# A change to a kernel

A Trainium2 kernel in raw Bass. Each change is traced through the code before it is run; then its result is given, and at the end why.

## The inputs

From the reference program:

~~~python
D_MODEL = 1024
BATCH = 1
SEQ = 128
DEPTH = 2
DEC_BATCH = 1
DEC_SEQ = 256
PAST_LEN = 128
GRID_W = 64
CHUNK = 128
EPS = 1e-6
A_GROUPS = 8
A_GROUP_DIM = 64
A_WIDTH = A_GROUPS * A_GROUP_DIM
B_HEADS = 8
B_QK_DIM = 64
B_V_DIM = 2 * B_QK_DIM
B_QK_WIDTH = B_HEADS * 2 * B_QK_DIM
B_WIDTH = B_HEADS * B_V_DIM
ROPE_THETA = 10000.0
ROPE_AXIS_DIM = B_QK_DIM // 2
ROPE_FREQS = ROPE_AXIS_DIM // 2
C_GROUPS = 4
C_GROUP_DIM = 128
C_WIDTH = C_GROUPS * C_GROUP_DIM
N_BRANCHES = 3
SPLIT_SIZES = (A_WIDTH, A_WIDTH, B_QK_WIDTH, B_QK_WIDTH, B_WIDTH, C_WIDTH, N_BRANCHES * D_MODEL)
IN_COLS = A_WIDTH * 2 + B_QK_WIDTH * 2 + B_WIDTH + C_WIDTH + N_BRANCHES * D_MODEL
N_EXPERTS = 16
N_EXPERT_GROUPS = 4
EXPERTS_PER_GROUP = N_EXPERTS // N_EXPERT_GROUPS
TOP_K = 2
D_EXPERT = 512
kernel_name = "hybrid_flow_prefix_diffattn_gmlp_fnet_moe"
_drawn_inputs = setup_inputs
def setup_inputs(seed: int = 0) -> dict:
    key = jax.random.key(seed)
    ks = iter(jax.random.split(key, 40))
    f32 = jnp.float32
    def nrm(shape, scale=1.0):
        return jax.random.normal(next(ks), shape, f32) * scale
    D = D_MODEL
    return {
        'x_prompt': nrm((BATCH, SEQ, D)),
        'x_sample': nrm((DEC_BATCH, DEC_SEQ, D)),
        'cache_k': nrm((DEC_BATCH, DEPTH, PAST_LEN, B_HEADS, 2 * B_QK_DIM)),
        'cache_v': nrm((DEC_BATCH, DEPTH, PAST_LEN, B_HEADS, B_V_DIM)),
        'c': nrm((DEC_BATCH, D)),
        'c_ctx': nrm((D,)),
        'w_mod': nrm((DEPTH, D, 6 * D), 0.1 * D ** -0.5),
        'b_mod': nrm((DEPTH, 6 * D), 0.02),
        'norm1_w': 1.0 + nrm((DEPTH, D), 0.02),
        'norm2_w': 1.0 + nrm((DEPTH, D), 0.02),
        'w_in': nrm((DEPTH, D, IN_COLS), D ** -0.5),
        'a_norm_w': 1.0 + nrm((DEPTH, A_WIDTH), 0.02),
        'a_w_s': nrm((DEPTH, A_GROUPS, CHUNK, CHUNK), CHUNK ** -0.5),
        'a_b_s': 1.0 + nrm((DEPTH, A_GROUPS, CHUNK), 0.1),
        'q_norm_w': 1.0 + nrm((DEPTH, B_QK_DIM), 0.02),
        'k_norm_w': 1.0 + nrm((DEPTH, B_QK_DIM), 0.02),
        'lambda_qk': nrm((DEPTH, 4, B_QK_DIM), 0.1),
        'subln_w': 1.0 + nrm((DEPTH, B_V_DIM), 0.02),
        'w_br_a': nrm((DEPTH, A_WIDTH, D), A_WIDTH ** -0.5),
        'w_br_b': nrm((DEPTH, B_WIDTH, D), B_WIDTH ** -0.5),
        'w_br_c': nrm((DEPTH, C_WIDTH, D), C_WIDTH ** -0.5),
        'w_out': nrm((DEPTH, D, D), D ** -0.5),
        'router_w': nrm((D, N_EXPERTS), D ** -0.5),
        'router_b': nrm((N_EXPERTS,), 0.01),
        'w_e_gate': nrm((DEPTH, N_EXPERTS, D, D_EXPERT), D ** -0.5),
        'w_e_up': nrm((DEPTH, N_EXPERTS, D, D_EXPERT), D ** -0.5),
        'w_e_down': nrm((DEPTH, N_EXPERTS, D_EXPERT, D), D_EXPERT ** -0.5),
    }
def setup_inputs(seed=0):
    import zlib
    import numpy as np
    out = dict(_drawn_inputs(seed))
    spreads = {}
    factors = {'cache_k': 3.346,
     'cache_v': 2.938,
     'norm1_w': 2.834,
     'norm2_w': 8.0,
     'a_norm_w': 8.0,
     'a_b_s': 8.0,
     'q_norm_w': 8.0,
     'k_norm_w': 2.8,
     'lambda_qk': 8.0,
     'subln_w': 8.0,
     'router_b': 6.254}
    for name, (base, spread) in spreads.items():
        noise = np.random.default_rng([zlib.crc32(name.encode()), seed]).standard_normal(out[name].shape)
        drawn = base * np.exp(spread * noise) if base else spread * noise
        out[name] = __import__('jax').numpy.asarray(drawn.astype(out[name].dtype))
    for name, factor in factors.items():
        out[name] = (out[name] * factor).astype(out[name].dtype)
    return out
~~~

## The kernel

This version passes the check below. Parts that the changes do not touch are left out, as marked.

~~~python
import math
import concourse.bass as bass
from concourse import mybir
F32 = mybir.dt.float32
F32R = mybir.dt.float32r
I32 = mybir.dt.int32
ACT = mybir.ActivationFunctionType
ALU = mybir.AluOpType
AX = mybir.AxisListType
P = 128
DEPTH = 2
D = 1024
NT = 3
T = NT * P
KD = D // P
W = 512
IN_COLS = 7680
HEADS = 8
MAPS = 2
DQ = 64
EPS = 1e-6
# ... lines 22 to 27 stand in the diff
MOD_FRONT = (0, 1, 2, 3)
MOD_DENSE = (6, 7, 8, 9)
# ... lines 30 to 42 left out
USES = [("in", b, 0, 4) for b in W_IN_ORDER]
# ... lines 44 to 54 left out
def lay_stream():
    chunks, low, counts, dense, moe = [], [], {}, [], []
# ... lines 57 to 64 left out
        for half in range(2):
# ... lines 66 to 101 left out
BR_USES = [u for u, use in enumerate(USES) if use[0] == "br"]
# ... lines 103 to 111 left out
R_YA = R_SV + 4
AUX = R_YA + 4
# ... lines 114 to 129 stand in the diff
    yc_hi=4, yc_ready=4, dft_copied=4,
    qk_sumsq=6, qk_summed=6, qk_meansq=2, qk_root=2, qk_normed=1, rope_ready=1,
# ... lines 132 to 136 left out
    logit_acc=1, logit_copied=1, score_done=1, mask_done=1, slot_acc=1, slot_done=1, flag_ready=1,
# ... lines 138 to 149 left out
SLOT_BASE = 0
def build(nc, io):
    sems = {}
    def sem(name):
        if name not in sems:
            sems[name] = nc.alloc_semaphore(name)
        return sems[name]
    def at(name, l, k):
        return l * PER[name] + CREDIT.get(name, 0) + k
    top = [(nc.sbuf_base + 63) // 64 * 64]
    def place(name, shape, dt, offset=None):
        size = 4 * math.prod(shape[1:])
        if offset is None:
            offset = top[0]
            top[0] += (size + 31) // 32 * 32
        return nc.alloc_sbuf_tensor_at(name, shape, dt, offset=offset)
    def room(size):
        offset = top[0]
        top[0] += size
        return offset
    x = place("x", [P, NT, D], F32)
# ... lines 171 to 177 stand in the diff
    assert 4 * KD * T == 4 * (RING_MOE - RING) * 2 * W
    wxh = place("wxh", [P, RING_MOE, 2, W], F32R, wh_at)
    wxl = place("wxl", [P, RING_MOE, 2, W], F32R, wl_at)
    gbc_at = top[0]
# ... lines 182 to 184 left out
    r_ya, r_yc, r_kc, r_z = room(12288), room(12288), room(8192), room(14336)
    uv = place("uv", [P, NT, 2 * W], F32, r_uv)
    merged = place("merged", [P, NT, D], F32, r_uv)
    xn = place("xn", [P, NT, D], F32, r_uv)
    qk = place("qk", [P, HEADS, 2, NT, P], F32, r_qk)
    ybT = place("ybT", [P, HEADS, 2, T], F32R, r_qk)
    modrow = place("modrow", [P, 2, W], F32, r_vv)
    brow = place("brow", [1, 4, W], F32, r_vv + 4096)
    own = [place("own0", [P, 4, W], F32, r_ya), place("own1", [P, 4, W], F32, r_ya + 8192),
# ... lines 194 to 200 stand in the diff
    gs_last = place("gs_last", [P, NT, W], F32, r_yc + 6144)
    yaT = place("yaT", [P, 2, 4, T], F32R, r_ya)
    ycT = place("ycT", [P, 2, 4, T], F32R, r_yc)
    mT = place("mT", [P, 2, KD, T], F32R, r_ya)
# ... lines 205 to 226 left out
    h2 = place("h2", [P, NT, D], F32, r_qk)
# ... lines 228 to 236 left out
    rt = place("rt", [P, 8, 192], F32, r_z)
    ident = place("ident", [P, P], F32)
    tri = place("tri", [P, 2, P], F32, r_kc + 7168)
# ... lines 240 to 246 stand in the diff
    rank_tri = place("rank_tri", [P, EG, EG], F32)
    sel2 = place("sel2", [P, 2], F32)
    selb = place("selb", [P, 2, P], F32)
    rope0 = place("rope0", [P, 2, 2, P], F32, r_yc + 9216)
# ... lines 251 to 258 stand in the diff
    mcol = place("mcol", [P, 32], F32)
    qkn = place("qkn", [P, 2, MAPS, DQ], F32)
# ... lines 261 to 263 left out
    scl = place("scl", [P, 2, KD, 2], F32)
    shf = place("shf", [P, 2, KD, 2], F32)
# ... lines 266 to 269 left out
    es = place("es", [P, 2, 3, MAPS], F32)
    er = place("er", [P, 3, MAPS], F32)
# ... lines 272 to 278 stand in the diff
    assert top[0] <= nc.sbuf_usable_end, (top[0], nc.sbuf_usable_end)
    ps = nc.alloc_psum_tensor("ps", [P, 8, W], F32)
    h2_rows = nc.dram_tensor("h2_rows", (T, ROW), F32).ap()
# ... lines 282 to 288 left out
    class Chain:
        def __init__(self, eng, name):
            self.eng, self.sem, self.n = eng, nc.alloc_semaphore(name), 0
        def link(self, ins):
            self.n += 1
            ins.then_inc(self.sem, 1)
            self.eng.wait_ge(self.sem, self.n)
# ... lines 296 to 434 left out
    def tensor_program(pe):
# ... lines 436 to 442 left out
        def transpose(out, in_, **kw):
            n = in_.shape[0]
            return pe.transpose(out, in_, ident[0:n, 0:n])
# ... lines 446 to 476 left out
        def gates_before(l, n, g):
            return 2 * GATE_BLOCKS.index((l, n)) + g
# ... lines 479 to 487 left out
        def block_columns(blocks, n):
            i = [m for _, m in blocks].index(n)
            turn_columns(blocks[i][0], n, i % 2, 5, 8 * n)
        def block_gate(blocks, n, g, bank=2):
            i = [m for _, m in blocks].index(n)
            l = blocks[i][0]
            pe.wait_ge(sem("gate_done"), gates_before(l, n, g))
            spread_gate(l, n, i % 2, bank, g)
# ... lines 496 to 506 left out
        for l in range(DEPTH):
            def aux_start(r):
                if r >= 2:
                    pe.wait_ge(sem("aux_free"), at("aux_free", l, r - 1))
                return ps[:, 6 + r % 2, :]
            def norm_round(which, r0, k):
                out = ps[:, 6 + (r0 + k) % 2, :]
                if k < 2:
                    aux_start(r0 + k)
                elif k % 2 == 0:
                    pe.wait_ge(sem("full_even"), at("full_even", l, (which * KD + k) // 2))
                else:
                    pe.wait_ge(sem("full_odd"), at("full_odd", l, (which * KD + k - 1) // 2))
                for t in range(NT):
                    if k == 0:
                        pe.wait_ge(sem("xn_done"), at("xn_done", l, which * NT + t + 1))
                    last = transpose(out[:, t * P:(t + 1) * P], xn[:, t, k * P:(k + 1) * P])
                last.then_inc(sem("aux_ready"), 1)
# ... lines 525 to 529 left out
            pe.wait_ge(sem("col_ready"), at("col_ready", l, 1))
# ... lines 531 to 552 left out
                                    pe.wait_ge(sem("hT_ready"), at("hT_ready", l, k + 1))
# ... lines 554 to 600 left out
                    out_mm(t, 3).then_inc(sem("out_tile"), 1)
                pe.wait_ge(sem("out_tile"), at("out_tile", l, NT))
# ... lines 603 to 607 left out
                    pe.wait_ge(sem("aux_free"), at("aux_free", l, R_DFT))
# ... lines 609 to 640 left out
                    pe.wait_ge(sem("gate_done"), gates_before(l, 4, 1))
                    spread_gate(l, 5, 1, 0, 1)
                elif p == 67:
                    pe.wait_ge(sem("gate_done"), gates_before(l, 5, 2))
# ... lines 645 to 658 left out
                last.then_inc(sem("aux_ready"), 1)
                out = aux_start(R_DFT + 3 * g + 1)
                pe.matmul(out[:, 0:256], f_in[:, 0, c], dft_pr[:, :, :].rearrange("p s n -> p (s n)"),
                          start=True, stop=True).then_inc(sem("aux_ready"), 1)
# ... lines 663 to 667 left out
                last.then_inc(sem("aux_ready"), 1)
# ... lines 669 to 675 left out
                last.then_inc(sem("aux_ready"), 1)
# ... lines 677 to 686 left out
                last.then_inc(sem("aux_ready"), 1)
# ... lines 688 to 694 left out
                last.then_inc(sem("aux_ready"), 1)
# ... lines 696 to 741 left out
            pe.wait_ge(sem("aux_free"), at("aux_free", l, AUX))
# ... lines 743 to 763 left out
            for h in range(HEADS):
# ... lines 765 to 776 left out
                last.then_inc(sem("aux_ready"), 1)
            pump(4)
            for k in range(KD):
# ... lines 780 to 785 left out
                last.then_inc(sem("aux_ready"), 1)
            pump(PAIRS_OUT - 2)
            pe.wait_ge(sem("out_evac"), at("out_evac", l, 1))
            blocks = beside_router(l)
            more = l + 1 < DEPTH
            def part(n, half):
                block_part(blocks, n, half)
            if more:
                part(0, 0)
                part(0, 1)
                part(1, 0)
                part(1, 1)
            else:
# ... lines 799 to 881 stand in the diff
                    last = pe.matmul(out, pick[:, k % 2, t, :], tokens_r[:, t, :], start=t == 0, stop=t == NT - 1)
# ... lines 883 to 933 left out
                pe.wait_ge(sem("gate_done"), gates_before(l, 11, 2))
            def expert(e, k):
# ... lines 936 to 962 left out
                for i in range(4):
                    down_pair(e, HEAD + i + (0 if last else 8), i)
                    if i == 0 and pairs and not last:
# ... lines 966 to 986 stand in the diff
            expert_loop(pe, expert)
# ... lines 988 to 1028 left out
    def scalar_program(act):
        chain = Chain(act, "act_chain")
        link = chain.link
# ... lines 1032 to 1056 left out
        def gate_row(l, n, bank, g):
            act.wait_ge(sem("gate_acc"), 2 * GATE_BLOCKS.index((l, n)) + g + 1)
            act.activation(gbc[:, n // 10, g, (n % 2) * W:(n % 2 + 1) * W], ps[:, bank, :], ACT.Copy
                           ).then_inc(sem("gate_done"), 1)
# ... lines 1061 to 1064 left out
        def block_row(blocks, n):
            i = [m for _, m in blocks].index(n)
            if i >= 2 and blocks[i - 2][1] not in GATES:
                act.wait_ge(sem("col_acc"), COL_BLOCKS.index(blocks[i - 2]) + 1)
            mod_row(*blocks[i], i % 2, i % 2)
# ... lines 1070 to 1077 left out
        for dst, src in first_loads():
# ... lines 1079 to 1087 left out
        for l in range(DEPTH):
# ... lines 1089 to 1124 left out
                act.wait_ge(sem("aux_ready"), at("aux_ready", l, r + 1))
# ... lines 1126 to 1129 left out
                act.wait_ge(sem("aux_ready"), at("aux_ready", l, r0 + k + 1))
                act.wait_ge(sem("col_ready"), at("col_ready", l, which + 1))
                if k > 1:
                    act.wait_ge(sem("hT_ready"), at("hT_ready", l, which * KD + k - 1))
# ... lines 1134 to 1136 left out
                ins.then_inc(sem("full_odd"), 1)
# ... lines 1138 to 1140 left out
                act.activation(hTh[:, k, :], full[:, k % 2, :], ACT.Copy).then_inc(sem("hT_hi"), 1)
            def norm_pair(which, r0, k):
                norm_full(which, r0, k + 1)
                norm_hi(which, k)
                norm_hi(which, k + 1)
# ... lines 1146 to 1150 left out
            def evac(u):
                kind, which, half, _ = USES[u]
                act.wait_ge(sem("pair_used"), use_end(l, u))
                base = bank_of(u)
                src = ps[:, base:base + NT, :]
# ... lines 1156 to 1169 left out
                elif which < 6:
                    s, h0 = (which - 2) // 2, 4 * (which % 2)
                    for t in range(NT):
                        ins = act.activation(qk[:, h0:h0 + 4, s, t, :],
                                             ps[:, base + t, :].rearrange("p (h d) -> p h d", h=4), ACT.Copy)
                    ins.then_inc(sem("in_evac"), 1)
                else:
                    c = (which - 6) * W
                    act.activation(vv[:, :, c:c + W], src, ACT.Copy).then_inc(sem("in_evac"), 1)
            base = DENSE0[l]
# ... lines 1180 to 1194 left out
                               ).then_inc(sem("qk_root"), 1)
            hi_to(6)
# ... lines 1197 to 1205 stand in the diff
            hi_to(10)
            mod_row(l, 7, 1, 7)
# ... lines 1208 to 1379 left out
            blocks = beside_router(l)
            more = l + 1 < DEPTH
# ... lines 1382 to 1384 left out
            for t in range(NT):
# ... lines 1386 to 1429 stand in the diff
                if isinstance(e, int) and e == 0 and q < RING:
                    act.wait_ge(sem("pair_used"), MOE0[l] - (MOE0[l] - 1 - q) % RING)
                elif not (isinstance(e, int) and e == 0 and q < RING_MOE):
# ... lines 1433 to 1446 left out
            def out_hi(k, pair):
                act.wait_ge(sem("pair_used"), pair)
                act.activation(oes[k % 2][:, 0, :].rearrange("p (b n) -> p b n", b=2), ps[:, 4:6, :], ACT.Identity,
                               scale=slot_gate[:, k % 4:k % 4 + 1]).then_inc(sem("out_hi"), 1)
# ... lines 1451 to 1517 left out
    def gpsimd_program(pool):
        def low_parts(first, end):
            for p in range(first, end):
                if LOW[p][0] == "lo_pool":
                    pool.wait_ge(sem("hi_done"), p + 1)
# ... lines 1523 to 1528 stand in the diff
            def fetch_rows(e, k):
                pool.wait_ge(sem("idx_ready"), at("idx_ready", l, 1) + e)
                pool.indirect_dma_start(xg[:, k % 2, :], None, h2_rows[:, :],
                                        bass.IndirectOffsetOnAxis(ap=slot_index[:, k % 4:k % 4 + 1], axis=0),
                                        bounds_check=last_row, oob_is_err=False).then_inc(sem(f"gathered{k % 2}"), 16)
            pool.wait_ge(sem("h2_out"), at("h2_out", l, 16 * (NT + 1)))
            for e in range(NE):
                fetch_rows(e, e)
    def vector_program(dve):
        chain = Chain(dve, "dve_chain")
        link = chain.link
        dve.sem_inc(sem("x_ready"), 1)
        def columns(l, i):
# ... lines 1542 to 1552 left out
            dve.tensor_tensor(scl[:, i, :, :], scl[:, i, :, :], by_group(8 * i), ALU.mult).then_inc(sem("col_ready"), 1)
            dve.wait_ge(sem("col_ready"), at("col_ready", l, 1 + i))
        for l in range(DEPTH):
# ... lines 1556 to 1570 left out
                dve.tensor_scalar(xn[:, t, :], x[:, t, :], st[:, 9 + t:10 + t], None, ALU.mult).then_inc(sem("xn_done"), 1)
            def norm_cols(which, r0):
                def low(j):
                    dve.wait_ge(sem("hT_hi"), at("hT_hi", l, which * KD + j + 1))
                    dve.sem_inc(sem("aux_free"), 1)
                    dve.tensor_tensor(hTl[:, j, :], full[:, j % 2, :], hTh[:, j, :].bitcast(F32), ALU.subtract
                                      ).then_inc(sem("hT_ready"), 1)
                for k in range(0, KD, 2):
                    r = r0 + k
                    dve.wait_ge(sem("aux_ready"), at("aux_ready", l, r + 1))
                    if k:
                        dve.wait_ge(sem("hT_ready"), at("hT_ready", l, which * KD + k - 1))
                    for g, c in ((0, slice(0, P)), (1, slice(P, T))):
                        ins = dve.tensor_scalar(full[:, 0, c], aux(r)[:, c], scl[:, which, k, g:g + 1],
                                                shf[:, which, k, g:g + 1], ALU.mult, ALU.add)
                    ins.then_inc(sem("full_even"), 1)
                    if k:
                        low(k - 1)
                    low(k)
                low(KD - 1)
# ... lines 1591 to 1593 left out
                                  ).then_inc(sem("aux_free"), 1)
                dve.wait_ge(sem("aux_free"), at("aux_free", l, r + 1))
# ... lines 1596 to 1635 left out
            def turned(s):
# ... lines 1637 to 1640 left out
                for t in range(NT):
# ... lines 1642 to 1650 left out
                    else:
                        for j in range(2):
                            src = v.rearrange("p h (a j c) -> p h a j c", j=2, c=16)[:, :, :, 1 - j, :]
                            dst = ropetmp[:, :, :].rearrange("p h (a j c) -> p h a j c", j=2, c=16)[:, :, :, j, :]
                            sn = rope[:, s, t - 1, 1, :].rearrange("p (a j c) -> p a j c", j=2, c=16)[:, :, j, :]
                            ins = dve.tensor_tensor(dst, src, sn.unsqueeze(1).to_broadcast([P, HEADS, 4, 16]), ALU.mult)
# ... lines 1657 to 1661 left out
                        ins = dve.tensor_tensor(v, v, ropetmp[:, :, :], ALU.add)
                        if s == 1 and t == NT - 1:
                            ins.then_inc(sem("qk_normed"), 1)
                        else:
                            link(ins)
                    yield
            def some(steps, n):
# ... lines 1669 to 1678 stand in the diff
                r = R_DFT + 3 * g
                dve.wait_ge(sem("aux_ready"), at("aux_ready", l, r + 1))
                if g:
                    dve.wait_ge(sem("aux_ready"), at("aux_ready", l, r))
                dve.tensor_copy(spec[:, :, P:T], aux(r).rearrange("p (s n) -> p s n", s=2)
                                ).then_inc(sem("aux_free"), 1)
                dve.wait_ge(sem("aux_ready"), at("aux_ready", l, r + 2))
                dve.tensor_copy(spec[:, :, 0:P], aux(r + 1)[:, 0:256].rearrange("p (s n) -> p s n", s=2)
                                ).then_inc(sem("aux_free"), 1)
                dve.wait_ge(sem("aux_free"), at("aux_free", l, r + 2))
                dve.sem_inc(sem("dft_copied"), 1)
# ... lines 1690 to 1698 left out
            for i in range(2):
                r = R_WS + i
                dve.wait_ge(sem("aux_ready"), at("aux_ready", l, r + 1))
                dve.tensor_copy(wsT[:, 4 * i:4 * i + 4, :], aux(r).rearrange("p (g n) -> p g n", g=4)
                                ).then_inc(sem("aux_free"), 1)
# ... lines 1704 to 1709 left out
            for t in range(NT):
                ins = dve.scalar_tensor_tensor(uv[:, t, W:2 * W], uv[:, t, W:2 * W], st[:, 9 + t:10 + t],
# ... lines 1712 to 1715 left out
            for i in range(4):
                r = R_SV + i
                dve.wait_ge(sem("aux_ready"), at("aux_ready", l, r + 1))
                for j in range(2):
                    g = 2 * i + j
                    u = uv[:, :, g * 64:(g + 1) * 64]
                    ins = dve.scalar_tensor_tensor(u, aux(r)[:, j * 192:(j + 1) * 192].rearrange("p (t c) -> p t c", t=NT),
                                                   scol[:, 16 + g:17 + g], u, ALU.add, ALU.mult)
                ins.then_inc(sem("aux_free"), 1)
            dve.wait_ge(sem("aux_free"), at("aux_free", l, R_SV + 4))
# ... lines 1726 to 1803 left out
                                         ALU.mult, ALU.subtract).then_inc(sem("aux_free"), 1)
                dve.wait_ge(sem("aux_free"), at("aux_free", l, r + 1))
# ... lines 1806 to 1810 left out
                                         ALU.mult, ALU.subtract).then_inc(sem("aux_free"), 1)
                dve.wait_ge(sem("aux_free"), at("aux_free", l, r + 1))
# ... lines 1813 to 1820 left out
            def add_out(half, t):
                c = slice(half * W, (half + 1) * W)
                ins = dve.tensor_tensor(gs[:, t, :], ps[:, 3 * half + t, :], gbc[:, 0, min(t, 1), c], ALU.mult)
                if t == NT - 1:
                    ins.then_inc(sem("out_evac"), 1)
                    dve.wait_ge(sem("out_evac"), at("out_evac", l, 1 + half))
                else:
                    link(ins)
                dve.tensor_tensor(x[:, t, c], x[:, t, c], gs[:, t, :], ALU.add).then_inc(sem(("x_half", "x_mid")[half]), 1)
# ... lines 1830 to 1835 left out
            dve.wait_ge(sem("out_tile"), at("out_tile", l, 1))
# ... lines 1837 to 1839 left out
            dve.wait_ge(sem("out_tile"), at("out_tile", l, 2))
            add_out(1, 1)
            tile_mean(NT + 1)
            dve.wait_ge(sem("out_tile"), at("out_tile", l, 3))
            add_out(1, 2)
# ... lines 1845 to 1851 stand in the diff
            link(dve.tensor_tensor(sb.rearrange("p (t e) -> p t e", t=NT), s_r[:, :, :],
                                   rb[:, :].unsqueeze(1).to_broadcast([P, NT, NE]), ALU.add))
# ... lines 1854 to 1865 left out
            link(dve.tensor_scalar(selv, rank, 2.0, None, ALU.is_lt))
            link(dve.tensor_tensor(wgt, selv, sb, ALU.mult))
# ... lines 1868 to 1874 stand in the diff
            link(dve.tensor_tensor(wgt, s_r[:, :, :].rearrange("p t e -> p (t e)"), m48, ALU.mult))
            link(dve.tensor_reduce(den[:, 0:3], wgt.rearrange("p (t e) -> p t e", t=NT), AX.X, ALU.add))
            link(dve.reciprocal(den[:, 3:6], den[:, 0:3]))
            dve.tensor_tensor(gate[:, :, :], wgt.rearrange("p (t e) -> p t e", t=NT),
# ... lines 1879 to 1888 stand in the diff
                if q % PAIRS_EXPERT in POOL_Q:
                    return
                dve.wait_ge(sem("hi_done"), used_at(l, e, q))
                dve.tensor_tensor(wxl[:, q % RING_MOE, :, :], raw[:, expert_chunk(l, 0, q)[0], :, :],
                                  wxh[:, q % RING_MOE, :, :].bitcast(F32), ALU.subtract).then_inc(sem("lo_dve"), 1)
            def make_pick(e, k):
                for t in range(NT):
                    ins = dve.tensor_scalar(pick[:, k % 2, t, :], iota[:, 0:P], slot[:, t, bass.ds(e, 1)], None, ALU.is_equal)
                ins.then_inc(sem("pick_ready"), 1)
            def slot_rows(e, k, out):
                dve.wait_ge(sem("idx_acc"), at("idx_acc", l, 1) + e)
                dve.tensor_scalar(slot_index[:, k % 4:k % 4 + 1], out, float(NO_TOKEN), None, ALU.add)
                dve.tensor_scalar(slot_token[:, k % 4:k % 4 + 1], out, float(NO_TOKEN), None, ALU.add).then_inc(sem("idx_ready"), 1)
# ... lines 1902 to 1906 left out
            def combine(count, c, write=False):
# ... lines 1908 to 1912 left out
                else:
                    dve.tensor_tensor(dst, ps[:, 6 + c % 2, :], dst, ALU.add).then_inc(sem("comb_done"), 1)
# ... lines 1915 to 2005 left out
            def turn(e, b):
# ... lines 2007 to 2021 left out
                for t in range(NT):
                    ins = dve.tensor_scalar(pick1[:, t, :], iota[:, 0:P], cnt[:, 2 + t:3 + t], None, ALU.is_equal)
# ... lines 2024 to 2043 left out
                for c in range(6):
                    t, half = c // 2, c % 2
                    dst = y[:, t, half * W:(half + 1) * W]
                    wait_pe(OVER_PE["part"] + c)
# ... lines 2048 to 2051 left out
            def add_moe(t):
                link(dve.tensor_tensor(y[:, t, :], y[:, t, :], gbc[:, 1, min(t, 1), :], ALU.mult))
                dve.tensor_tensor(x[:, t, :], x[:, t, :], y[:, t, :], ALU.add).then_inc(sem("x_ready"), 1)
# ... lines 2055 to 2066 left out
        ]
    def const_loads():
# ... lines 2069 to 2075 stand in the diff
    N_CONST = len(const_loads())
    with nc.Block() as block:
# ... lines 2078 to 2087 left out
def tables():
# ... lines 2089 to 2096 left out
    t["t_rank_tri"] = np.broadcast_to((j[None, :] < j[:, None]).astype(f), (P, EG, EG)).copy()
    rows = np.zeros((P, 2), f)
    rows[0::32, 0] = 1
# ... lines 2100 to 2106 stand in the diff
    cos, sin = np.cos(ang), np.sin(ang)
    c = np.stack([cos, cos], 2).reshape(2 * P, 64)
    s = np.stack([-sin, sin], 2).reshape(2 * P, 64)
# ... lines 2110 to 2121 left out
def kernel(**inputs):
# ... lines 2123 to 2126 left out
    arrays, io = {}, {}
# ... lines 2128 to 2130 left out
    for name, a in arrays.items():
        io[name] = nc.dram_tensor(name, a.shape, F32, kind="ExternalInput").ap()
    for name, shape in _OUTS:
        io[name] = nc.dram_tensor(name, shape, F32, kind="ExternalOutput").ap()
# ... lines 2135 to 2137 left out
~~~

## The check

Each version is built for the chip and then run in the instruction-level simulator with its race detector on. The run must end, and the outputs must be finite and agree with the reference within bounds. A version can fail by a data race, a semaphore race, a deadlock, NaN or inf, wrong values, a read of memory that it has not written, or a refusal by the build. The simulator fills memory that was never written with NaN and refuses most reads of bytes that still belong to an earlier tile. The race detector takes semaphore waits and drains, with what follows from them, as order. Queue order serves between TensorE's matmuls and transposes, except in the row-tile case below; on another engine it does not order a compute instruction's write after an earlier compute instruction's read, whatever the distance. It also counts as data races, when nothing orders them, two engines on one PSUM bank and 32-partition quadrant, reads included; two matmuls from different row tiles of one tiling mode into one bank and quadrant; and two Pool instructions in which different Q7 cores both read or both write the same 16 partitions, the cores being counted from each operand's start partition. A wait on an engine's compute instruction covers its earlier compute instructions. Most reads of SBUF or PSUM bytes last written under another tensor's name are refused, padding included.

## Change 1, to the kernel above

~~~diff
--- before.py
+++ after.py
@@ -22,6 +22,7 @@
 NE = 16
 EG = 4
 RAW = 6
+FILL = (2, 2, 2, 3, 8)
 RING = 3
 RING_MOE = 6
 LAM_INIT = [0.8 - 0.6 * math.exp(-0.3 * l) for l in range(DEPTH)]
@@ -114,16 +115,15 @@
 R_YB = AUX
 R_MERGED = R_YB + HEADS
 R_NORM2 = R_MERGED + KD
-R_LOGITS = R_NORM2 + KD
-R_BACK = R_LOGITS + 1
-AUX_ROUNDS = R_BACK + 2 * NT
+AUX_ROUNDS = R_NORM2
 ROW = D + NE
 NO_TOKEN = 2 * T
 COMBINED = 6 * (NE // 2)
 PER = dict(
     col_ready=2,
     x_half=NT, sumhalf=NT, out_tile=NT, sumsq=2 * NT, meansq=2 * NT, root=2 * NT, xn_done=2 * NT,
-    full_even=KD, full_odd=KD, hT_hi=2 * KD, hT_ready=2 * KD,
+    full_even=KD // 2, full_odd=KD // 2, hT_hi=KD, hT_ready=KD,
+    tile_turned=2 * NT, tile_front=NT, tile_back=NT, tok_acc=1, back_acc=2 * NT, row_copied=2 * NT,
     aux_ready=AUX_ROUNDS, aux_free=AUX_ROUNDS,
     in_evac=N_IN, gate_evac=3 * 6, br_evac=3 * 6, out_evac=2,
     v_sumsq=1, v_meansq=1, v_root=1, vn_done=1, ya_tok=1, ya_hi=4, ya_ready=4,
@@ -171,7 +171,9 @@
     raw = place("raw", [P, RAW, 2, W], F32)
     wh_at = top[0]
     wh = place("wh", [P, RING, 2, W], F32R)
+    h_at = top[0]
     hTh = place("hTh", [P, KD, T], F32R)
+    hT = place("hT", [P, NT, KD, P], F32, h_at)
     wl_at = top[0]
     wl = place("wl", [P, RING, 2, W], F32R)
     hTl = place("hTl", [P, KD, T], F32R)
@@ -194,7 +196,7 @@
            place("own2", [P, 4, W], F32, r_kc), place("own3", [P, 4, W], F32, side)]
     own += [place(f"own{4 + i}", [P, 4, W], F32, r_qk + 8192 * i) for i in range(3)]
     junk2 = place("junk2", [P, 2, W], F32, r_z + 8192)
-    logT = place("logT", [2 * NE, T], F32, r_z + 6144)
+    logT = place("logT", [P, T], F32, r_z + 6144)
     vv = place("vv", [P, NT, D], F32, r_vv)
     f_in = place("f_in", [P, NT, W], F32, r_f)
     gs = place("gs", [P, NT, W], F32, r_f)
@@ -240,7 +242,6 @@
     iota = place("iota", [P, T], F32, r_f + 4096)
     tokens = place("tokens", [P, NT, 2], F32, r_yc + 11264)
     tokens_r = place("tokens_r", [P, NT, 2], F32R)
-    ident_r = place("ident_r", [P, P], F32R)
     slot_token = place("slot_token", [P, 4], F32)
     slot_index = place("slot_index", [P, 4], I32)
     slot_gate = place("slot_gate", [P, 4], F32)
@@ -251,8 +252,8 @@
     crow = place("crow", [16, P], F32, r_yc + 7168)
     cs = place("cs", [P, KD, 32], F32)
     rw = place("rw", [P, KD, NE], F32, r_yc + 7680)
-    rwhl = place("rwhl", [P, KD, 2 * NE], F32R)
-    eye2 = place("eye2", [2 * NE, NE], F32)
+    rw32 = place("rw32", [P, KD, 2 * NE], F32)
+    eye4 = place("eye4", [P, NE], F32)
     rb = place("rb", [P, NE], F32)
     srow = place("srow", [57, P], F32, r_z + 12288)
     scol = place("scol", [P, 57], F32)
@@ -272,7 +273,7 @@
     subc = place("subc", [P, 1], F32)
     s_r = place("s_r", [P, NT, NE], F32)
     slot = place("slot", [P, NT, NE], F32)
-    mask = place("mask", [P, NT, NE], F32)
+    mask = place("mask", [P, NT + 1, NE], F32)
     gate = place("gate", [P, NT, NE], F32)
     cnt = place("cnt", [P, 8], F32)
     flag = place("flag", [P, 2], I32)
@@ -799,83 +800,101 @@
                 part(10, 0)
                 part(10, 1)
                 part(11, 0)
-            def logits(k):
-                pe.wait_ge(sem("hT_ready"), at("hT_ready", l, KD + k + 1))
-                if k == 0:
+            def turn_tile(t):
+                base = 2 if t == 1 else 6
+                if t == 0:
+                    pe.wait_ge(sem("aux_free"), at("aux_free", l, AUX_ROUNDS))
+                if t == 2:
+                    pe.wait_ge(sem("tile_front"), at("tile_front", l, 1))
+                    pe.wait_ge(sem("tile_back"), at("tile_back", l, 1))
+                pe.wait_ge(sem("xn_done"), at("xn_done", l, NT + t + 1))
+                for k in range(KD):
+                    last = transpose(ps[:, base + k // 4, k % 4 * P:(k % 4 + 1) * P], xn[:, t, k * P:(k + 1) * P])
+                    if k % 4 == 3:
+                        last.then_inc(sem("tile_turned"), 1)
+            def logits(t):
+                if t == 0:
+                    pe.wait_ge(sem("out_evac"), at("out_evac", l, 2))
                     pe.wait_ge(sem("rw_ready"), 1)
-                    pe.wait_ge(sem("const_r"), 2)
-                pe.matmul(ps[0:2 * NE, 4, 0:T], rwhl[:, k, :], hTh[:, k, :], start=k == 0, stop=False)
-                last = pe.matmul(ps[0:NE, 4, 0:T], rwhl[:, k, 0:NE], hTl[:, k, :], start=False, stop=k == KD - 1)
-                if k == KD - 1:
+                for half in range(2):
+                    name = ("tile_front", "tile_back")[half]
+                    pe.wait_ge(sem(name), at(name, l, t + 1))
+                    for j in range(4):
+                        last = pe.matmul(ps[32 * j:32 * j + 32, 4, t * P:(t + 1) * P], rw32[:, 4 * half + j, :],
+                                         hT[:, t, 4 * half + j, :], start=half == 0, stop=half == 1)
+                if t == NT - 1:
                     last.then_inc(sem("logit_acc"), 1)
-            norm_round(1, R_NORM2, 0)
-            norm_round(1, R_NORM2, 1)
-            pe.wait_ge(sem("out_evac"), at("out_evac", l, 2))
+            def token_logits():
+                pe.wait_ge(sem("logit_copied"), at("logit_copied", l, 1))
+                for t in range(NT):
+                    last = pe.matmul(ps[:, 4, t * NE:(t + 1) * NE], logT[:, t * P:(t + 1) * P], eye4[:, :], start=True, stop=True)
+                last.then_inc(sem("tok_acc"), 1)
+            def back(t):
+                base = 6 if t == 1 else 2
+                if t < 2:
+                    pe.wait_ge(sem("tile_front"), at("tile_front", l, t + 2))
+                    pe.wait_ge(sem("tile_back"), at("tile_back", l, t + 2))
+                for half in range(2):
+                    if t == 2:
+                        pe.wait_ge(sem("row_copied"), at("row_copied", l, half + 1))
+                    for i in range(4):
+                        last = transpose(ps[:, base + half, i * P:(i + 1) * P], hT[:, t, 4 * half + i, :])
+                    last.then_inc(sem("back_acc"), 1)
+            def counts():
+                out = ps[:, 4, :]
+                pe.wait_ge(sem("mask_done"), at("mask_done", l, 1))
+                pe.wait_ge(sem("tri_in"), 16 * (l + 1))
+                m64 = mask[:, :, :].rearrange("p t e -> p (t e)")
+                pe.matmul(out[:, 0:64], tri[:, 0, :], m64, start=True, stop=False)
+                for d in range(1, NT + 1):
+                    last = pe.matmul(out[:, d * NE:64], tri[:, 1, :], m64[:, 0:64 - d * NE], start=False, stop=d == NT)
+                last.then_inc(sem("slot_acc"), 1)
+            def spin(n, bank):
+                for _ in range(n):
+                    pe.matmul(ps[:, bank, 0:2 * P], ident[:, :], selb[:, :, :].rearrange("p a n -> p (a n)"), start=True, stop=True)
             if more:
+                turn_tile(0)
+                turn_tile(1)
+                turn_tile(2)
+                part(2, 0)
+                logits(0)
                 turn_small(l + 1)
                 block_columns(blocks, 0)
-            for k in range(KD):
-                if k + 2 < KD:
-                    norm_round(1, R_NORM2, k + 2)
-                logits(k)
-                if more:
-                    if k == 1:
-                        part(2, 0)
-                    elif k == 2:
-                        block_columns(blocks, 1)
-                    elif k == 3:
-                        part(2, 1)
-                    elif k == 5:
-                        part(3, 0)
-                elif k == 3:
-                    part(11, 1)
-            if more:
+                logits(1)
+                part(2, 1)
+                logits(2)
+                block_columns(blocks, 1)
+                part(3, 0)
+                token_logits()
+                back(0)
+                back(1)
+                part(3, 1)
+                back(2)
                 block_columns(blocks, 2)
-            out = aux_start(R_LOGITS)
-            pe.wait_ge(sem("logit_copied"), at("logit_copied", l, 1))
-            for t in range(NT):
-                last = pe.matmul(out[:, t * NE:(t + 1) * NE], logT[:, t * P:(t + 1) * P], eye2[:, :], start=True, stop=True)
-            last.then_inc(sem("aux_ready"), 1)
-            if more:
-                part(3, 1)
+                counts()
+                part(10, 0)
+                block_columns(blocks, 3)
             else:
-                block_gate(blocks, 10, 0)
-            def back(i):
-                t, half = i // 2, i % 2
-                out = aux_start(R_BACK + i)
-                for k in range(4):
-                    for s, src in enumerate((hTh, hTl)):
-                        last = pe.matmul(out[:, k * P:(k + 1) * P], src[:, 4 * half + k, t * P:(t + 1) * P], ident_r[:, :],
-                                         start=s == 0, stop=s == 1)
-                last.then_inc(sem("aux_ready"), 1)
-            for i in range(6):
-                back(i)
-                if more:
-                    if i == 1:
-                        block_columns(blocks, 3)
-                    elif i == 3:
-                        part(10, 0)
-                elif i == 2:
-                    block_gate(blocks, 10, 1)
-                elif i == 5:
-                    block_gate(blocks, 11, 0)
-            out = ps[:, 3, :]
-            pe.wait_ge(sem("out_evac"), at("out_evac", l, 2))
-            pe.wait_ge(sem("mask_done"), at("mask_done", l, 1))
-            pe.wait_ge(sem("tri_in"), 16 * (l + 1))
-            for t in range(NT):
-                for s in range(t + 1):
-                    pe.matmul(out[:, t * NE:(t + 1) * NE], tri[:, 0 if s == t else 1, :], mask[:, s, :],
-                              start=s == 0, stop=s == t)
-            for s in range(NT):
-                last = pe.matmul(out[:, NT * NE:(NT + 1) * NE], tri[:, 1, :], mask[:, s, :],
-                                 start=s == 0, stop=s == NT - 1)
-            last.then_inc(sem("slot_acc"), 1)
-            if more:
-                part(10, 1)
-                block_gate(blocks, 10, 0)
-            else:
-                block_gate(blocks, 11, 1)
+                spin(FILL[0], 2)
+                turn_tile(0)
+                spin(FILL[1], 2)
+                turn_tile(1)
+                turn_tile(2)
+                part(11, 1)
+                logits(0)
+                logits(1)
+                block_gate(blocks, 10, 0, 0)
+                logits(2)
+                block_gate(blocks, 10, 1, 0)
+                token_logits()
+                back(0)
+                back(1)
+                block_gate(blocks, 11, 0, 1)
+                back(2)
+                block_gate(blocks, 11, 1, 1)
+                spin(FILL[2], 5)
+                counts()
+                spin(FILL[3], 5)
             def token_sums(e, k, out):
                 pe.wait_ge(sem("pick_ready"), at("pick_ready", l, 1) + e)
                 for t in range(NT):
@@ -966,21 +985,23 @@
                         combine(e * 3 + (5 - 6), 5, (0, 1))
                     if i == 1 and is_expert(e, NE - 2):
                         turn_act(NE - 1)
-            pe.wait_ge(sem("aux_free"), at("aux_free", l, AUX_ROUNDS))
+            pe.wait_ge(sem("row_copied"), at("row_copied", l, 2 * NT))
             token_sums(0, 0, ps[:, 6, 0:2])
             token_sums(1, 1, ps[:, 7, 0:2])
             if more:
+                part(10, 1)
+                block_gate(blocks, 10, 0)
                 part(11, 0)
                 block_gate(blocks, 10, 1)
+                part(11, 1)
+                pe.wait_ge(sem("gate_done"), gates_before(l, 11, 0))
+            else:
+                spin(FILL[4], 5)
+                pe.wait_ge(sem("gate_done"), gates_before(l, 11, 2))
             pe.wait_ge(sem("slot_done"), at("slot_done", l, 1))
             rows_landed(0, 0)
             for half in range(2):
                 turn_rows(0, half, 3 + half).then_inc(sem("X_acc"), 1)
-            if more:
-                part(11, 1)
-                pe.wait_ge(sem("gate_done"), gates_before(l, 11, 0))
-            else:
-                pe.wait_ge(sem("gate_done"), gates_before(l, 11, 2))
             if l + 1 < DEPTH:
                 pe.wait_ge(sem("col_ready"), at("col_ready", l + 1, 1))
             head()
@@ -1197,9 +1218,9 @@
             evac(0)
             if l == 0:
                 act.wait_ge(sem("const_in"), 16 * N_CONST)
-                act.activation(rwhl[:, :, 0:NE], rw[:, :, :], ACT.Copy).then_inc(sem("rw_hi"), 1)
-                act.activation(tokens_r[:, :, :], tokens[:, :, :], ACT.Copy).then_inc(sem("const_r"), 1)
-                act.activation(ident_r[:, :], ident[:, :], ACT.Copy).then_inc(sem("const_r"), 1)
+                act.wait_ge(sem("rw_zero"), 2)
+                act.activation(tokens_r[:, :, :], tokens[:, :, :], ACT.Copy)
+                act.activation(rw32[:, :, 0:NE], rw[:, :, :], ACT.Copy).then_inc(sem("rw_ready"), 1)
             hi_to(7)
             mod_row(l, 6, 0, 6)
             own_load(l, 7)
@@ -1386,44 +1407,55 @@
                 half_squares(1, t)
                 tile_root(NT + t)
             act.dma_start(iota[:, :], io["t_iota"]).then_inc(sem("iota_in"), 16)
+            act.wait_ge(sem("col_ready"), at("col_ready", l, 2))
+            def tile_front(t):
+                base, g = 2 if t == 1 else 6, min(t, 1)
+                act.wait_ge(sem("tile_turned"), at("tile_turned", l, 2 * t + 1))
+                for k in range(4):
+                    ins = act.activation(hT[:, t, k, :], ps[:, base, k * P:(k + 1) * P], ACT.Identity,
+                                         scale=scl[:, 1, k, g:g + 1], bias=shf[:, 1, k, g:g + 1])
+                ins.then_inc(sem("tile_front"), 1)
+            def row_copy(i):
+                t, half = i // 2, i % 2
+                base = 6 if t == 1 else 2
+                act.wait_ge(sem("back_acc"), at("back_acc", l, i + 1))
+                act.activation(h2[:, t, half * W:(half + 1) * W], ps[:, base + half, :], ACT.Copy).then_inc(sem("row_copied"), 1)
+                if half:
+                    act.wait_ge(sem("row_copied"), at("row_copied", l, i + 1))
+                    act.dma_start(h2_rows[t * P:(t + 1) * P, 0:D], h2[:, t, :]).then_inc(sem("h2_out"), 16)
+            tile_front(0)
+            block_row(blocks, 0 if more else 10)
+            tile_front(1)
+            if more:
+                block_row(blocks, 1)
+            tile_front(2)
+            if not more:
+                block_row(blocks, 11)
+                gate_row(l, 10, 0, 0)
             warm(l, ACT.Sigmoid)
-            for n in (0, 1) if more else (10,):
-                block_row(blocks, n)
-            for k in range(0, KD, 2):
-                norm_pair(1, R_NORM2, k)
-                if k == 4:
-                    block_row(blocks, 2 if more else 11)
-            act.wait_ge(sem("logit_acc"), at("logit_acc", l, 1))
-            act.activation(logT[:, :], ps[0:2 * NE, 4, 0:T], ACT.Copy).then_inc(sem("logit_copied"), 1)
-            act.wait_ge(sem("aux_ready"), at("aux_ready", l, R_LOGITS + 1))
-            act.activation(s_r[:, :, :].rearrange("p t e -> p (t e)"), ps[:, 6 + R_LOGITS % 2, 0:NT * NE], ACT.Sigmoid
+            if more:
+                block_row(blocks, 2)
+            else:
+                gate_row(l, 10, 0, 1)
+            act.wait_ge(sem("tok_acc"), at("tok_acc", l, 1))
+            act.activation(s_r[:, :, :].rearrange("p t e -> p (t e)"), ps[:, 4, 0:NT * NE], ACT.Sigmoid
                            ).then_inc(sem("score_done"), 1)
             warm(l, ACT.Silu)
-            act.wait_ge(sem("score_done"), at("score_done", l, 1))
-            act.sem_inc(sem("aux_free"), 1)
+            for i in range(4):
+                row_copy(i)
             if more:
                 block_row(blocks, 3)
             else:
-                gate_row(l, 10, 2, 0)
-            for i in range(2 * NT):
-                r = R_BACK + i
-                t, half = i // 2, i % 2
-                act.wait_ge(sem("aux_ready"), at("aux_ready", l, r + 1))
-                ins = act.activation(h2[:, t, half * W:(half + 1) * W], ps[:, 6 + r % 2, :], ACT.Copy)
-                ins.then_inc(sem("aux_free"), 1)
-                if half:
-                    act.wait_ge(sem("aux_free"), at("aux_free", l, r + 1))
-                    act.dma_start(h2_rows[t * P:(t + 1) * P, 0:D], h2[:, t, :]).then_inc(sem("h2_out"), 16)
-                if not more and i == 3:
-                    gate_row(l, 10, 2, 1)
+                gate_row(l, 11, 1, 0)
+            row_copy(4)
+            row_copy(5)
             act.wait_ge(sem("gate_ready"), at("gate_ready", l, 1))
             act.dma_start(h2_rows[:, D:ROW].rearrange("(t p) e -> p t e", p=P), gate[:, :, :]).then_inc(sem("h2_out"), 16)
             if more:
                 block_row(blocks, 10)
                 gate_row(l, 10, 2, 0)
             else:
-                gate_row(l, 11, 2, 0)
-                gate_row(l, 11, 2, 1)
+                gate_row(l, 11, 1, 1)
             def expert_hi(e, q):
                 place, value = expert_chunk(l, e, q)
                 act.wait_ge(landed[place], value)
@@ -1523,6 +1555,8 @@
                     pool.tensor_tensor(wl[:, p % RING, :, :], raw[:, PAIR_CHUNK[p] % RAW, :, :],
                                        wh[:, p % RING, :, :].bitcast(F32), ALU.subtract).then_inc(sem("lo_pool"), 1)
         pool.memset(cs[:, :, :], 0.0).then_inc(sem("cs_zero"), 1)
+        pool.memset(rw32[:, :, :], 0.0).then_inc(sem("rw_zero"), 1)
+        pool.memset(mask[:, NT, :], 0.0).then_inc(sem("rw_zero"), 1)
         for l in range(DEPTH):
             low_parts(DENSE0[l], MOE0[l])
             last_row = pool.to_reg(T - 1)
@@ -1669,10 +1703,6 @@
                 for _ in range(n):
                     next(steps, None)
             dve.wait_ge(sem("rope_ready"), at("rope_ready", l, 1))
-            if l == 0:
-                dve.wait_ge(sem("rw_hi"), 1)
-                dve.tensor_tensor(rwhl[:, :, NE:2 * NE], rw[:, :, :], rwhl[:, :, 0:NE].bitcast(F32), ALU.subtract
-                                  ).then_inc(sem("rw_ready"), 1)
             sums(0)
             q_steps = turned(0)
             for g in range(4):
@@ -1845,7 +1875,17 @@
             tile_rows(NT + 1)
             tile_mean(NT + 2)
             tile_rows(NT + 2)
-            norm_cols(1, R_NORM2)
+            def tile_back(t):
+                base, g = 2 if t == 1 else 6, min(t, 1)
+                dve.wait_ge(sem("tile_turned"), at("tile_turned", l, 2 * t + 2))
+                for k in range(4):
+                    ins = dve.tensor_scalar(hT[:, t, 4 + k, :], ps[:, base + 1, k * P:(k + 1) * P], scl[:, 1, 4 + k, g:g + 1],
+                                            shf[:, 1, 4 + k, g:g + 1], ALU.mult, ALU.add)
+                ins.then_inc(sem("tile_back"), 1)
+            for t in range(NT):
+                tile_back(t)
+            dve.wait_ge(sem("logit_acc"), at("logit_acc", l, 1))
+            dve.tensor_copy(logT[:, :], ps[:, 4, 0:T]).then_inc(sem("logit_copied"), 1)
             dve.wait_ge(sem("score_done"), at("score_done", l, 1))
             sb, selv, gt, eq = rt[:, 0, 0:48], rt[:, 1, 0:48], rt[:, 2, :], rt[:, 3, :]
             rank, pair, grank, wgt, den = rt[:, 4, 0:48], rt[:, 5, 0:12], rt[:, 5, 16:28], rt[:, 6, 0:48], rt[:, 7, 0:6]
@@ -1868,7 +1908,7 @@
             link(dve.tensor_reduce(pair, wgt.rearrange("p (g i) -> p g i", i=EG), AX.X, ALU.add))
             ranks(pair, grank, NT)
             link(dve.tensor_scalar(grank, grank, 1.0, None, ALU.is_lt))
-            m48 = mask[:, :, :].rearrange("p t e -> p (t e)")
+            m48 = mask[:, 0:NT, :].rearrange("p t e -> p (t e)")
             dve.tensor_tensor(m48.rearrange("p (g i) -> p g i", i=EG), selv.rearrange("p (g i) -> p g i", i=EG),
                               grank.unsqueeze(2).to_broadcast([P, 12, EG]), ALU.mult).then_inc(sem("mask_done"), 1)
             dve.wait_ge(sem("mask_done"), at("mask_done", l, 1))
@@ -1879,10 +1919,10 @@
                               den[:, 3:6].unsqueeze(2).to_broadcast([P, NT, NE]), ALU.mult).then_inc(sem("gate_ready"), 1)
             dve.wait_ge(sem("gate_ready"), at("gate_ready", l, 1))
             dve.wait_ge(sem("slot_acc"), at("slot_acc", l, 1))
-            link(dve.scalar_tensor_tensor(slot[:, :, :].rearrange("p t e -> p (t e)"), ps[:, 3, 0:48], SLOT_BASE + 1.0, m48,
+            link(dve.scalar_tensor_tensor(slot[:, :, :].rearrange("p t e -> p (t e)"), ps[:, 4, 0:48], SLOT_BASE + 1.0, m48,
                                           ALU.add, ALU.mult))
             link(dve.tensor_scalar(slot[:, :, :], slot[:, :, :], -1.0, None, ALU.add))
-            link(dve.tensor_reduce(cnt[:, 0:1], ps[:, 3, 48:64], AX.X, ALU.max))
+            link(dve.tensor_reduce(cnt[:, 0:1], ps[:, 4, 48:64], AX.X, ALU.max))
             dve.tensor_scalar(flag[:, 0:1], cnt[:, 0:1], float(P - SLOT_BASE), None, ALU.is_gt).then_inc(sem("flag_ready"), 1)
             dve.sem_inc(sem("slot_done"), 1)
             def expert_lo(e, q):
@@ -2069,7 +2109,7 @@
         return [
             (tokens[:, :, :], io["t_tokens"]),
             (rank_tri[:, :, :], io["t_rank_tri"]), (selb[:, :, :], io["t_selb"]),
-            (eye2[:, :], io["t_eye2"]),
+            (eye4[:, :], io["t_eye4"]),
             (rw[:, :, :], io["router_w"].rearrange("(k p) e -> p k e", p=P)),
             (rb[:, :], io["router_b"].rearrange("(a e) -> a e", a=1).broadcast_to([P, NE])),
         ]
@@ -2100,7 +2140,7 @@
     rows[1::32, 1] = 1
     t["t_sel2"] = rows
     t["t_selb"] = np.repeat(rows[:, :, None], P, 2)
-    t["t_eye2"] = np.concatenate([np.eye(NE, dtype=f)] * 2)
+    t["t_eye4"] = np.tile(np.eye(2 * NE, NE, dtype=f), (4, 1))
     n = np.arange(2 * P)
     freq = (np.float32(10000.0) ** (-np.arange(16, dtype=f) / f(16))).astype(f)
     ang = np.stack([(n // 64).astype(f)[:, None] * freq, (n % 64).astype(f)[:, None] * freq], 1)
~~~

### Trace

1. Hunks in order.
- FILL is added, used at indices 0 to 4.
- AUX_ROUNDS falls by 15 (8 + 1 + 6). full_even, full_odd, hT_hi and hT_ready are halved. tile_turned, tile_front, tile_back, tok_acc, back_acc and row_copied are added.
- hT is laid over hTh; logT grows to 128 partitions; ident_r goes; rwhl becomes rw32; eye2 becomes eye4; mask gains a fourth block.
- PE: turn_tile (banks 6,7 or 2,3), logits and counts (bank 4), back (banks 2,3 or 6,7), spin (banks 2 and 5), gates 10 and 11 into banks 0 and 1. part(10,1) and part(11,1) move around token_sums and turn_rows.
- ACT: rw32 and tokens_r copies, tile_front, row_copy, new gate order. Pool: two memsets. DVE: tile_back, the logT copy, m48, slot read from bank 4. Host: t_eye4.

2. Space and legality. ident_r returns 512 bytes and mask takes 64; rw32 keeps 1024 and eye4 keeps 64. hT is 3·8·128·4 = 12288 bytes, exactly hTh. SBUF use shrinks. The ACT scale and bias operands are [P,1] columns, and no Pool operand is in PSUM.

3. Round totals. Removed aux_ready increments: 8 from norm_round(1), 1 from logits, 6 from back. Removed aux_free increments: 8 in norm_cols, 1 after score_done, 6 in the copies. Both drop by 15, as AUX_ROUNDS does. hT_ready gives 8 per layer from the first norm and PER is KD = 8; full_even gives 4 against KD // 2. tile_turned gives 2 per tile, 6 = 2*NT. No drift reaches layer 1.

4. turn_tile. For t=0, k=0..3 fills bank 6 and increments to 1, k=4..7 fills bank 7 and increments to 2. ACT waits `2 * t + 1` and reads bank 6; DVE waits `2 * t + 2` and reads bank 7. At t=1 the banks are 2 and 3, whose last readers are add_out(0,2) and add_out(1,0). out_evac 1 covers the former; xn_done for tile 1 comes from tile_rows(NT + 1), which DVE issues after add_out(1, 2), so the latter is covered. At t=2 banks 6 and 7 return, behind tile_front 1 and tile_back 1. At t=0 `aux_free ... AUX_ROUNDS` frees 6 and 7.

5. Is hT overwritten or read under another name? The old hTh readers are the in and gate matmuls on PE and `low` on DVE. PE waited on hT_ready, and tile_turned follows from PE, so ACT and DVE write after both. Every later read uses hT. At the far end wxh chunks 3..5 cover these bytes with no wait for e=0. ACT issues expert_hi after row_copy(5), which waited for back_acc 6, PE's last read of hT. Closed.

6. logits arithmetic. For tile t, half 0 starts quadrants j=0..3 with k=j; half 1 adds k=4+j. The Trainium skill's PSUM page says a start clears bits by bank and quadrant. Quadrants are distinct, and tile t−1 has finished both halves before tile t's start clears the bank's bits, without touching data. Output partitions start at 0, 32, 64, 96, and K is 128 throughout, so only column tiles differ. Rows 16..31 of each quadrant come from zero columns of rw32. Are those written? Pool zeroes all of rw32, and ACT waits `rw_zero` 2 before its copy.

7. eye4 is four copies of a 32×16 eye, so logT's product sums the four quadrants. Bank 4 passes PE, DVE (logit_acc, logit_copied), PE (tok_acc), ACT sigmoid (score_done), DVE mask_done, PE counts, DVE slot_acc. Each hand-over has a wait. Its first PE write waits out_evac 2. turn_rows into banks 3 and 4 waits slot_done and, earlier, row_copied 6.

8. counts. d=0 gives tri0 on all four blocks. d=1 adds tri1·m0 to block 1, tri1·m1 to block 2, tri1·m2 to block 3; d=2 and d=3 complete the sums. Block 3 is tri0·0 plus all three totals. The zero block is written by Pool before rw_zero 2, ordered to PE through rw_ready. The first 16 columns never meet stop=True; the wait on slot_acc orders the read.

9. tokens_r lost its const_r wait. It is copied by ACT just before rw32, and PE's rw_ready wait covers ACT's earlier instruction. Closed.

10. back. back(0) uses banks 2,3 after tile_front 2 and tile_back 2; back(1) uses 6,7 after both reach 3; back(2) waits row_copied 1 for bank 2 and 2 for bank 3. row_copy uses the same bases, and rows land at t, half·512. The DMA waits row_copied i+1. token_sums on banks 6,7 waits row_copied 6.

11. Queue order, last layer. ACT: front 0, row 10, front 1, front 2, row 11, gate (10,0), gate (10,1), sigmoid, copies 0..3, gate (11,0), copies 4,5, gate_ready, gate (11,1). PE issues part(11,1) before logits; gate (10,0) before logits(2); gate (10,1) before token_logits; gate (11,0) after back(1); gate (11,1) before counts. gate_ready does not depend on slot_acc. Gates reuse bank 0 or 1 after that row left it, each later g behind gate_done. No cycle.

12. Queue order, first layer. block_row(2) needs col_acc of block 0 and part(2,1), both ahead of tok_acc on PE. block_row(3) needs part(3,1), issued after back(1), whose waits are already met. block_columns(3) needs block_row(3), which follows row_copy(3). block_row(10) needs part(10,1), after row_copied 6, which ACT has passed. pick_ready needs counts, already issued. No cycle in the printed lines.

13. Moved gate wait: before turn_rows PE now waits gate_done for block 10 in the first layer and for block 11 in the last. ACT's second gate of block 10 stands in left-out lines; whether anything before it needs X_acc is not printed. Likewise part(3,1) now runs beside h2 writes over own4 and part of own5; its buffer index is left out. Neither is shown to fail.

14. spin. Bank 2 is free through out_evac 1, and bank 5 through out_evac 2; PE order and later waits cover the rest. ident and selb are complete constants.

15. Weighing. No printed line gives a fault. The riskiest new access is hT over hTh, later covered by wxh; row_copy's back_acc wait closes it. The remaining doubt is the unseen place of the block-10 gate and the own buffer of part(3,1). The forecast is that the version should pass.

Verdict before the run: it passes the check (chance of passing: 77 in 100).

### Result

The version passed the check.

## Why change 1 passed

A near version failed with a data race:

~~~text
PsumBankConflict: PSUM bank conflict (core 0): PE WRITE(ps) and the earlier DVE READ(ps) both use PSUM bank 5, partitions 0-31, and nothing orders them: the earlier instruction is DVE instruction #1138 and engine PE is only synchronized with DVE instructions through #1127.
Prior Instruction I-16953 : DVE TensorTensor wait:S[out_tile]>=6 out=[dt.float32@gs_77_set+1024:[[1536, 128], [1, 512]]] in=[dt.float32@ps_set+2560:[[4096, 128], [1, 512]], dt.float32@gbc_58_set+1536:[[4096, 128], [1, 512]]] op=AluOpType.mult  update:S[out_evac]++1
[cut]
~~~

From that version to this one:

~~~diff
--- before.py
+++ after.py
@@ -876,7 +876,7 @@
                 block_columns(blocks, 3)
             else:
-                spin(FILL[0], 5)
+                spin(FILL[0], 2)
                 turn_tile(0)
-                spin(FILL[1], 5)
+                spin(FILL[1], 2)
                 turn_tile(1)
                 turn_tile(2)
~~~

The easiest place to break was the filler in the last layer. PE has waited only for `out_evac` at 1 when it reaches `spin(FILL[0], 2)`, while DVE may still be in `add_out(1, t)`, which reads banks 3, 4 and 5. Bank 2 was last read by `add_out(0, 2)`, whose instruction is the one that increments `out_evac` to 1, so `spin(..., 2)` is ordered behind its reader.

The near version spun in bank 5. Its message names DVE #1138: `wait:S[out_tile]>=6` is the third tile (t = 2) of layer 1, and `ps_set+2560` is 5 * 512, bank 5, so this is `add_out(1, 2)`, updating `out_evac`. PE was synchronized only through #1127. The message does not name the PE instruction, but the repair changes only two lines, so it is a matmul of `spin(FILL[0], 5)` or of `spin(FILL[1], 5)`.

The wait for `out_evac` at 2 stands in `logits(0)`, later on PE. The spins left in bank 5, `FILL[2]`, `FILL[3]` and `FILL[4]`, come after it. The rule, two engines on one bank and quadrant with nothing ordering them, comes from the check and the message; the Trainium skill's PSUM page reports the same pairing as a `PSUM_COLLISION` error on trn2.

The trace in hindsight. The forecast was right. Step 14 decided it: bank 2 is free through `out_evac` 1 and bank 5 through `out_evac` 2, not 1, which is the fault of the near version. Step 15 nevertheless ranked hT over hTh as the riskiest access.

One number in step 8 is true but too small: "The first 16 columns never meet stop=True". With `stop=d == NT` only d=3 stops, and it writes columns 48 to 63, so all of the first 48 never meet it; the values are unaffected.

Steps 11 and 13 rested partly on left-out lines: when a row leaves bank 0 or 1, where ACT's second gate of block 10 stands, and the buffer of `part(3, 1)`. The pass settles those doubts for the simulator.

To carry over. When dummy matmuls are added to fill PE idle time, find for each one the last reader of its PSUM bank and check that a semaphore wait covering that reader stands before it on PE, not merely later in the same layer.
